# A change to a kernel

A Trainium2 kernel in raw Bass. Each change is traced through the code before it is run; then its result is given, and at the end why.

## The inputs

From the reference program:

~~~python
D_MODEL = 1024
BATCH = 1
SEQ = 1024
DEPTH = 1
MLA_HEADS = 8
MLA_Q_LORA = 256
MLA_KV_LORA = 128
MLA_NOPE_DIM = 64
MLA_ROPE_DIM = 32
MLA_V_DIM = 64
ROPE_THETA = 10000.0
Q_BLOCK = 128
SC_DIM = 256
SC_WIDTH = 3
SSD_HEADS = 4
SSD_HEAD_DIM = 64
SSD_GROUPS = 2
SSD_STATE = 128
SSD_CONV_WIDTH = 4
SSD_CHUNK = 128
FFN_DIM = 2816
FFN_CONV_WIDTH = 3
NORM_EPS = 1e-6
MLA_QK_DIM = MLA_NOPE_DIM + MLA_ROPE_DIM
MLA_OUT = MLA_HEADS * MLA_V_DIM
SSD_DIM = SSD_HEADS * SSD_HEAD_DIM
SSD_CONV_DIM = SSD_DIM + 2 * SSD_GROUPS * SSD_STATE
SSD_IN = SSD_DIM + SSD_CONV_DIM + SSD_HEADS
IN_WIDTHS = (MLA_Q_LORA, MLA_KV_LORA, MLA_ROPE_DIM, SC_DIM, SC_DIM, SC_DIM, SSD_IN)
IN_SPLITS = tuple(int(v) for v in np.cumsum(IN_WIDTHS)[:-1])
D_IN = sum(IN_WIDTHS)
D_MIX = MLA_OUT + SC_DIM + SSD_DIM
N_HEADS_A = 4
HEAD_DIM_A = 64
W_A = N_HEADS_A * 2 * HEAD_DIM_A
N_HEADS_B = 4
HEAD_DIM_B = D_MODEL // 8
W_B = N_HEADS_B * HEAD_DIM_B
CONV_W = 4
MLSTM_CHUNK = 64
EPS = 1e-6
def setup_inputs(seed=0):
    out = dict(first_inputs(seed))
    for name, value in second_inputs(seed + 1).items():
        if name != "x":
            out[name + "_2"] = value
    return out
def setup_inputs(seed=0):
    import zlib
    import numpy as np
    out = dict(_drawn_inputs(seed))
    spreads = {}
    factors = {'norm_ffn_pre': 2.82,
     'norm_ffn_post': 11.037,
     'mla_q_norm': 8.0,
     'mla_kv_norm': 8.0,
     'ssd_conv_b': 7.781,
     'ssd_dt_bias': 22.368,
     'ssd_norm': 30.112,
     'norm_a_2': 111.666,
     'norm_b_2': 96.828,
     'ssd_a_log': 8.0,
     'ffn_conv_b': 4.972,
     'norm_post_2': 13.955}
    for name, (base, spread) in spreads.items():
        noise = np.random.default_rng([zlib.crc32(name.encode()), seed]).standard_normal(out[name].shape)
        drawn = base * np.exp(spread * noise) if base else spread * noise
        out[name] = __import__('jax').numpy.asarray(drawn.astype(out[name].dtype))
    for name, factor in factors.items():
        out[name] = (out[name] * factor).astype(out[name].dtype)
    return out
~~~

## The kernel

This version passes the check below. Parts that the changes do not touch are left out, as marked.

~~~python
from contextlib import ExitStack, contextmanager
import numpy as np
import concourse.bass as bass
from concourse import mybir
ALU = mybir.AluOpType
ACT = mybir.ActivationFunctionType
AX = mybir.AxisListType
F32 = mybir.dt.float32
F32R = mybir.dt.float32r
BF16 = mybir.dt.bfloat16
I32 = mybir.dt.int32
P = 128
S = 1024
# ... lines 14 to 16 left out
HALF = 512
# ... lines 18 to 37 left out
    at, out = 0, {}
# ... lines 39 to 56 left out
SPLIT0, _ = starts(SPLITS)
VECTORS = [("norm_mix_pre", 8), ("norm_mix_post", 8), ("norm_ffn_pre", 8), ("norm_ffn_post", 8),
           ("norm_pre_2", 8), ("norm_post_2", 8), ("mla_q_norm", 2), ("mla_kv_norm", 1),
# ... lines 60 to 66 stand in the diff
def program(nc, wts, x_in, pos, vec_in, sq_in, aug_in, lam_in, y_out):
    spill = nc.dram_tensor("x_spill", (P, KT * S), F32).ap()
    with ExitStack() as ctx:
# ... lines 70 to 72 left out
        def at(name, kb, shape, dt=F32):
            return nc.alloc_sbuf_tensor_at(name, shape, dt, offset=base + int(kb * KB))
# ... lines 75 to 77 left out
        RAW = at("RAW", 32, [P, KT, S])
# ... lines 79 to 81 left out
        WH = at("WH", 136, [P, 2, KT * P], F32R)
        WL = at("WL", 144, [P, 2, KT * P], F32R)
# ... lines 84 to 86 left out
        vec = at("vec", 204, [P, NVEC])
        cols = at("cols", 204 + 1.25, [P, 16])
# ... lines 89 to 92 left out
        assert NVEC * 4 <= 1.25 * KB
        ident, ones, below, rope_sum = (sqf[:, n, :] for n in range(4))
        aheadf = at("aheadf", 152, [P, P])
# ... lines 96 to 102 stand in the diff
        AB = at("AB", 0, [P, 2, S])
        EX = at("EX", 8, [P, 2, S])
        DD = at("DD", 16, [P, 2, 2, HALF])
        PP = at("PP", 152, [P, 2, 2, HALF])
        STATE = at("STATE", 170, [P, 2, P // 2])
        LEFT = at("LEFT", 169.25, [P, 2, 4])
        PAST = at("PAST", 169.375, [P, 2])
        BT = at("BT", 60, [P, 4, P])
        XS = at("XS", 62, [P, 4, P])
# ... lines 112 to 114 left out
        DIAG = at("DIAG", 168, [P, S])
        TABR = RAW[:, 6, :]
        ANG = RAW[:, 4, :]
# ... lines 118 to 124 stand in the diff
        KNH = at("KNH", 24, [P, 1, S], F32R)
        KNL = at("KNL", 28, [P, 1, S], F32R)
        QOP = at("QOP", 88, [P, 2, 2, S])
# ... lines 128 to 131 left out
        GH = at("GH", 172, [P, 2, S], F32R)
        GL = at("GL", 180, [P, 2, S], F32R)
# ... lines 134 to 144 left out
        DV = at("DV", 20, [P, TT, P])
        NQ = at("NQ", 164, [P, S])
        NK = at("NK", 168, [P, S])
# ... lines 148 to 157 stand in the diff
        MX = at("MX", 12, [P, S])
        MVT, MV = DVT, DV
        MSUM = at("MSUM", 26, [P, HALF])
        MH = at("MH", 28, [P, S])
        MR = [NQ, NK]
        MC = [at("MCQ", 196, [P, S]), at("MCK", 200, [P, S])]
# ... lines 164 to 207 left out
        ssd_rows, sel_set = sem("ssd_rows"), sem("sel_set")
# ... lines 209 to 231 left out
        gate_rows, m_sel = sem("gate_rows"), sem("m_sel")
# ... lines 233 to 247 left out
        def v(name, k=0):
            return vec[:, VEC0[name] + k:VEC0[name] + k + 1]
# ... lines 250 to 256 left out
            def psum(self, k):
                return PG[:, self.slot(k), :]
# ... lines 259 to 264 left out
            def free(self, k):
                return g_free[self.slot(k)]
# ... lines 267 to 269 left out
        class Steps:
            def __init__(self, eng, semaphore):
                self.eng, self.sem, self.n, self.off = eng, semaphore, 0, 0
            def __call__(self, ins):
                ins.then_inc(self.sem, 1)
# ... lines 275 to 289 left out
            def psum(self, k):
                return (PTf, POf)[k % 2]
# ... lines 292 to 295 left out
            def free(self, k):
                return p_free[k % 2]
# ... lines 298 to 300 left out
        def down_bank(wide, g, k):
            def bank(m):
                return (wide, 2 * (m // 4) + m % 2) if m % 4 < 2 else (g, k + 2 * (m // 4) + m % 2)
# ... lines 304 to 307 left out
        DIFF_WIDE = FFN_WIDE + 2 + 4 * (FFN_PAIRS - 2)
# ... lines 309 to 346 left out
        def halves(m):
            return slice((m % 2) * HALF, (m % 2 + 1) * HALF)
        class Halves:
# ... lines 350 to 352 left out
            def bank(self, m):
                return PG[:, 1, halves(m)]
            def free(self, m):
                return hb_free[m % 2]
# ... lines 357 to 365 left out
        def _(sp):
            sp.dma_start(vec[:, :], vec_in).then_inc(const_in, 16)
# ... lines 368 to 380 left out
        def _(pool):
# ... lines 382 to 385 left out
            def split_part(i, n, q, reused=True):
                slot, part = n % 2, halves(q)
# ... lines 388 to 391 left out
                pool.tensor_tensor(WH[:, slot, part], WR[:, slot, part], zero[:, :].to_broadcast([P, HALF]),
                                   ALU.add).then_inc(w_hi, 1)
                pool.wait_ge(w_hi, 4 * i + (2 * n + q + 1))
                pool.tensor_tensor(WL[:, slot, part], WR[:, slot, part], WH[:, slot, part].bitcast(F32),
                                   ALU.subtract).then_inc(w_split, 1)
# ... lines 397 to 399 left out
            def add_rows(i, j):
# ... lines 401 to 408 left out
                pool.tensor_tensor(out, MP[:, j % 2, a:], prior, ALU.add).then_inc(m_rows, 1)
# ... lines 410 to 455 left out
        def _(pe):
# ... lines 457 to 586 left out
                turn(g.psum(t), RAW[:, t, :]).then_inc(g_ready, 1)
            norm("mix_pre")
            def mixer_rows(grp, hh, wide, k):
# ... lines 590 to 596 stand in the diff
                pe.wait_ge(xbc_ready, (1, 4)[grp])
                wide.before(pe, k)
                turn(wide.psum(k), XBC[:, grp, :]).then_inc(p_ready, 1)
            def turn_b(grp):
                pe.wait_ge(xbc_ready, (2, 5)[grp])
                Wide(4 * grp + 2).wait_free(pe, 0)
                for t in range(4):
                    m = pe.transpose(PT[:, 0, t * P:(t + 1) * P], XBC[:, 2 + grp, t * P:(t + 1) * P], ident)
# ... lines 605 to 682 left out
            def beside(half):
# ... lines 684 to 688 left out
                elif half == 9:
                    pe.wait_ge(ssd_rows, 1)
                    turn(Wide(0).psum(0), DR).then_inc(p_ready, 1)
# ... lines 692 to 844 left out
            def down(banks, u, pair, i=0, stride=0):
                pe.wait_ge(f_lo, 2 * pair + 2)
                for m in range(DOWN):
                    if m % 2 == 0:
                        slot = unit("ffn", u + m // 4, i, stride, (m % 4) // 2)
                    bank, k = banks(m)
# ... lines 851 to 854 left out
                    last.then_inc(bank.done, 1)
            def down_part(h, m, x):
# ... lines 857 to 861 left out
                for c in range(2):
                    b = 4 * (m % 2) + 2 * x + c
                    w = slice(b * P, (b + 1) * P)
                    ins = pe.matmul(last_bank(n), WH[:, slot, w], hi[:, c, halves(h)],
                                    start=x == 0 and c == 0, stop=False)
                    if c == 0 and x == (h == 0 and m in (1, 2, 3)):
                        ins.then_inc(w_used[1 - m % 2], 1)
                    pe.matmul(last_bank(n), WH[:, slot, w], lo[:, c, halves(h)], start=False, stop=False)
                    ins = pe.matmul(last_bank(n), WL[:, slot, w], hi[:, c, halves(h)], start=False,
                                    stop=x == 1 and c == 1)
                if x == 1:
                    ins.then_inc(g_ready, 1)
# ... lines 874 to 913 left out
            def fill(hb, stage, unit0, n, i, stride, m0=None):
                u, h, part = n // 4, (n // 2) % 2, n % 2
                slot = unit(stage, unit0 + u, i, stride, part)
                bank = n // 2 if m0 is None else m0 + h
# ... lines 918 to 932 left out
            def turn_halves(hb, m0, src, through=()):
                for m in (m0, m0 + 1):
                    hb.before(pe, m)
                    for b in range(4):
                        t = 4 * (m % 2) + b
                        ins = pe.transpose(hb.bank(m)[:, b * P:(b + 1) * P],
                                           src[:, t * P:(t + 1) * P], ident)
                        if m == m0 and b < len(through):
                            ins.then_inc(through[b], 1)
                    ins.then_inc(hb_ready, 1)
# ... lines 943 to 947 left out
            def diff_head(i, last=False):
# ... lines 949 to 1004 left out
                spread(hb, 8 if last else 10, ones, SQ[:, 0, :])
# ... lines 1006 to 1010 left out
            hb = Halves("mlstm_first")
            for n in range(4):
# ... lines 1013 to 1019 stand in the diff
            def mlstm_head(i, last=False):
                hb = Halves("mlstm", i, ML_HALVES)
                def next_head(start, end):
# ... lines 1023 to 1044 left out
                def row_sums():
                    primed(pe, m_rows, i * TT + TT)
                    pe.matmul(PT[:, 1, :], ones, MSUM[:, :], start=True, stop=True).then_inc(m_used, 1)
# ... lines 1048 to 1119 left out
        def _(act):
# ... lines 1121 to 1175 left out
            for t in range(TT):
# ... lines 1177 to 1179 left out
                act.activation(T[:, t % 2, :], RAW[:, t, :], ACT.Square,
                               accum_out=cols[:, t:t + 1]).then_inc(x_squared, 1)
# ... lines 1182 to 1191 left out
            act.dma_start(POSI[:, :], pos.to_broadcast([P, S])).then_inc(pos_in, 16)
            split("mix_pre", HH)
            def log1p_rows(base, rows, n_dve):
                act.wait_ge(rows_dve, n_dve + 1)
                act.activation(rows[1], rows[1], ACT.Exp, scale=-1.0).then_inc(rows_act, 1)
                act.wait_ge(rows_dve, n_dve + 2)
                act.activation(rows[3], rows[2], ACT.Ln).then_inc(rows_act, 1)
# ... lines 1199 to 1207 left out
            def in_root(name, width, out):
                act.wait_ge(n_sq_used, NORM_TILES0[name] + dict(NORMS)[name])
                act.activation(out, POf, ACT.Sqrt, bias=v("eps"), scale=1.0 / width).then_inc(n_root, 1)
            def spread_copy(wide, k, hh):
                wide.ready(act, k)
                act.activation(AB[:, hh, :], wide.psum(k), ACT.Copy).then_inc(wide.free(k), 1)
            def decays(grp, j):
# ... lines 1215 to 1226 left out
                if j == 0:
                    act.wait_ge(left_set, grp + 1)
                    act.activation(LEFT[:, :, :], LEFT[:, :, :], ACT.Exp).then_inc(left_exp, 1)
# ... lines 1230 to 1252 left out
                act.activation(RAW[:, 4 + j, :], T[:, 0, :], ACT.Copy, scale=v("sc_conv", 3 * j + 2))\
                   .then_inc(in_act, 1)
# ... lines 1255 to 1261 stand in the diff
            for k in (IN_Q, IN_Q + 1):
                g.wait_free(act, k)
# ... lines 1264 to 1332 left out
            for i in range(MLA_HEADS // 2):
                def exp(t, hh):
                    n = mla_group(i, t, hh)
                    act.wait_ge(m_neg, i * (2 * TT) + (2 * t + hh + 1))
                    act.activation(PR[t % 2][:, hh, 0:(t + 1) * P], g.psum(n)[:, 0:(t + 1) * P],
                                   ACT.Exp, bias=cols[:, 2 + hh:3 + hh],
                                   accum_out=cols[:, 4 + hh:5 + hh]).then_inc(m_exp, 1)
# ... lines 1340 to 1397 left out
            def tile(g, k, pair, x):
                tile_no = 2 * pair + x
                for part, buf in ((0, VG), (1, VU)):
                    g.ready(act, k + part)
                    if not (isinstance(tile_no, int) and tile_no == 0):
                        act.wait_ge(f_prod, tile_no)
                    act.activation(buf[:, :], g.psum(k + part), ACT.Identity,
                                   bias=ffn_vec(part, 3, pair, x),
                                   scale=ffn_vec(part, 2, pair, x)).then_inc(f_act, 1)
                    if part == 0:
                        g.wait_free(act, k)
                        act.activation(SG[:, :], VG[:, :], ACT.Silu).then_inc(f_silu, 1)
# ... lines 1410 to 1435 left out
            act.dma_start(lam_sb[:, :], lam_in.to_broadcast([P, 4 * 64])).then_inc(lam_loaded, 16)
# ... lines 1437 to 1454 left out
            for k in range(KT):
                chain_hi(3, k)
# ... lines 1457 to 1465 stand in the diff
            act.activation(cols[:, 8:10], cols[:, 8:10], ACT.Exp).then_inc(lam_exp, 1)
            log1p_rows(1, GROWS, 2)
            wide = Wide(DIFF_WIDE)
            wide.ready(act, 0)
            act.activation(NK[:, :], wide.psum(0), ACT.Copy).then_inc(wide.free(0), 1)
            act.wait_ge(spilled, 16 * (1 + KT // 2))
            act.wait_ge(aug_k, 1)
            for rows, c in ((slice(64, 66), 0), (slice(0, 2), 1)):
                act.dma_start(DQ[rows, c, :], aug_in[0]).then_inc(aug_loaded, 16)
                act.dma_start(DK[rows, c, :], aug_in[1]).then_inc(aug_loaded, 16)
            g.wait_free(act, 1)
            wide.wait_free(act, 0)
# ... lines 1478 to 1481 left out
            act.activation(DVT0, wide.psum(1), ACT.Copy).then_inc(d_v, 1)
            act.wait_ge(d_v, 1)
            act.sem_inc(wide.free(1), 1)
            g.ready(act, 2)
            act.activation(RAW[:, 4, :], g.psum(2), ACT.Silu).then_inc(g.free(2), 1)
            def diff_head(i, last=False):
                hb = Halves("diff", i, DIFF_HALVES)
                def exp(t, c):
                    act.wait_ge(d_neg, i * diff_neg(TT - 1, 1) + diff_neg(t, c))
                    act.activation(DP[:, t % 2, c, 0:(t + 1) * P], diff_scores(t, c), ACT.Exp,
                                   bias=cols[:, 4 + 2 * (t % 2) + c:5 + 2 * (t % 2) + c],
# ... lines 1493 to 1506 left out
                def next_half(m):
# ... lines 1508 to 1514 left out
                    act.activation(out, hb.bank(m), fn).then_inc(hb.free(m), 1)
# ... lines 1516 to 1556 left out
            def gate_rows_spread(hb, m0, head, read=None):
                for n, (buf, fn, done) in enumerate(((MN, ACT.Copy, m_mn), (ME, ACT.Exp, m_me))):
                    if n == 1 and read is not None:
                        act.wait_ge(m_den, read)
                    for m in (m0 + 2 * n, m0 + 2 * n + 1):
                        hb.ready(act, m)
                        act.activation(buf[:, halves(m)], hb.bank(m), fn).then_inc(done, 1)
# ... lines 1564 to 1572 left out
            for m in range(2):
                hb.ready(act, m)
                act.activation(MO[:, halves(m)], hb.bank(m), ACT.Sigmoid).then_inc(hb.free(m), 1)
# ... lines 1576 to 1580 left out
            def mlstm_head(i, last=False):
# ... lines 1582 to 1612 left out
                for j in range(TT):
# ... lines 1614 to 1618 left out
                    if j < TT - 1:
                        acol = ACOL[:, j, i:i + 1] if last else ACOL[:, j, bass.ds(i, 1)]
                        m = act.activation(MD[:, j % 2, (j + 1) * P:], MN[:, (j + 1) * P:], ACT.Exp,
                                           bias=acol)
# ... lines 1623 to 1655 left out
                else:
                    for m in (14, 15):
                        hb.ready(act, m)
                        act.activation(MO[:, halves(m)], hb.bank(m), ACT.Sigmoid).then_inc(hb.free(m), 1)
# ... lines 1660 to 1711 left out
        def _(dve):
# ... lines 1713 to 1729 left out
            def split(name, make, lo):
                t0, n = SPLIT0[name], dict(SPLITS)[name]
                def low(k):
# ... lines 1733 to 1741 left out
                    dve.tensor_tensor(lo[:, k, :], raw, HI[name][:, k, :].bitcast(F32),
                                      ALU.subtract).then_inc(s_lo, 1)
# ... lines 1744 to 1760 left out
            def add_square(n, k):
                dve.wait_ge(sq_new, n + 1)
                primed(dve, sq_sum, n)
                dve.tensor_tensor(SQ[:, 0, :], SQ[:, 0, :], T[:, k, :], ALU.add).then_inc(sq_sum, 1)
# ... lines 1765 to 1769 left out
            def add_half(stage, m):
# ... lines 1771 to 1773 left out
                dve.tensor_tensor(SUM[:, cut], SUM[:, cut], half_square(m), ALU.add).then_inc(sq_sum, 1)
# ... lines 1775 to 1780 left out
            def chain_residual(j, k, vname):
# ... lines 1782 to 1786 left out
                dve.tensor_tensor(X[:, k, cut], X[:, k, cut], chain_t(j, k), ALU.add).then_inc(c_x, 1)
# ... lines 1788 to 1794 left out
            def chain_low(j, k):
                cut = halves(j)
                dve.wait_ge(c_hi, KT * j + (k + 1))
                dve.tensor_tensor(HL[:, k, cut], chain_tn(j, k), HH[:, k, cut].bitcast(F32),
                                  ALU.subtract).then_inc(c_lo, 1)
# ... lines 1800 to 1803 left out
            def taps(g, k, out, weights, then):
                for d, w in enumerate(weights, 1):
                    ins = dve.scalar_tensor_tensor(out[:, d:], g.psum(k)[:, 0:S - d], w, out[:, d:],
# ... lines 1807 to 1809 left out
                    else:
                        ins.then_inc(g.free(k), 1)
# ... lines 1812 to 1820 left out
            factors("mix_pre", cols[:, 0:TT], SQ[:, 0, :]).then_inc(n_sq, 1)
# ... lines 1822 to 1824 left out
            def softplus(rows, raw, bias, n_act):
                x0, y, u, l, s = rows[0:5]
                if raw is not None:
                    step(dve.tensor_scalar(x0, raw, bias, None, ALU.add))
                dve.scalar_tensor_tensor(y, x0, -1.0, x0, ALU.mult, ALU.max).then_inc(rows_dve, 1)
                dve.wait_ge(rows_act, n_act + 1)
                dve.tensor_scalar(u, y, 1.0, None, ALU.add).then_inc(rows_dve, 1)
                step(dve.tensor_scalar(s, y, -0.25, 1.0 / 3.0, ALU.mult, ALU.add))
                step(dve.tensor_tensor(s, s, y, ALU.mult))
                step(dve.tensor_scalar(s, s, -0.5, None, ALU.add))
                step(dve.tensor_tensor(s, s, y, ALU.mult))
                step(dve.tensor_scalar(s, s, 1.0, None, ALU.add))
                step(dve.tensor_tensor(s, s, y, ALU.mult))
                dve.wait_ge(rows_act, n_act + 2)
                step(dve.tensor_tensor(s, s, l, ALU.subtract))
                step(dve.tensor_scalar(u, y, 1.0 / 64, None, ALU.is_lt))
                step(dve.tensor_tensor(s, s, u, ALU.mult))
                step(dve.tensor_tensor(l, l, s, ALU.add))
                step(dve.scalar_tensor_tensor(x0, x0, 0.0, l, ALU.max, ALU.add))
# ... lines 1844 to 1854 left out
            def table():
# ... lines 1856 to 1859 left out
                dve.tensor_tensor(DR[64:128, :], DR[64:128, :], RAW[64:128, 6, :], ALU.mult)\
                   .then_inc(krot_t, 1)
            def normed(name, tiles, vname, roots):
                dve.wait_ge(n_root, NORM_INDEX[name] + 1)
                step(dve.reciprocal(roots, roots))
                for n, k in enumerate(tiles):
# ... lines 1866 to 1888 stand in the diff
                for hh in range(2):
                    c = 2 * grp + hh
                    (Wide(4 * grp), Wide(4 * grp + 2))[hh].wait_free(dve, 1 - hh)
                    blocks = [x[:, hh, :].rearrange("p (t n) -> p t n", t=TT) for x in (EX, AB)]
                    step(dve.tensor_tensor(blocks[0], blocks[1],
                                           NAC[:, :, c:c + 1].to_broadcast([P, TT, P]), ALU.add))
                    dve.scalar_tensor_tensor(blocks[0], blocks[0], 0.0, below_blocks, ALU.min, ALU.add)\
                       .then_inc(dd_ready, 1)
                for hh in range(2):
                    c = 2 * grp + hh
                    dve.tensor_scalar(PAST[:, hh:hh + 1], AB[:, hh, HALF - 1:HALF], -1.0, None, ALU.mult)
                    ins = dve.tensor_scalar(LEFT[:, hh, :], NAC[:, 0:4, c], AB[:, hh, HALF - 1:HALF], None,
                                            ALU.add)
                ins.then_inc(left_set, 1)
            def by_tile(x):
                return x.rearrange("p (t n) -> p t n", t=TT)
            def tokens_set(grp, wide, k):
                wide.ready(dve, k)
                turned = by_tile(wide.psum(k))
                for hh in range(2):
                    c = 2 * grp + hh
                    ins = dve.tensor_tensor(XD[:, :, hh, :],
# ... lines 1911 to 1914 left out
                    else:
                        ins.then_inc(ssd_x, 1)
                dve.wait_ge(ssd_x, grp + 1)
                dve.sem_inc(wide.free(k), 1)
# ... lines 1919 to 1923 left out
            def output_half(grp, h):
                cut = halves(h)
                dve.wait_ge(pv_used, 16 * grp + 8 * h + 8)
                dve.scalar_tensor_tensor(YS[:, grp, cut], XBC[:, grp, cut], v("ssd_d", grp), PO[:, h, :],
                                         ALU.mult, ALU.add).then_inc(ssd_acc, 1)
# ... lines 1929 to 1941 left out
            def left_tokens(grp):
                dve.wait_ge(left_exp, grp + 1)
                for hh in range(2):
                    half = slice(hh * 64, (hh + 1) * 64)
                    ins = dve.tensor_tensor(XS[:, :, half], XD[:, 0:4, hh, :],
                                            LEFT[:, hh, :].rearrange("p (t a) -> p t a", a=1)
                                            .to_broadcast([P, 4, 64]), ALU.mult)
                ins.then_inc(xs_ready, 1)
# ... lines 1950 to 1980 left out
            conv(0)
            wide = Wide(0)
# ... lines 1983 to 1989 stand in the diff
            for k in range(3):
                dve.sem_inc(s_raw, 1)
# ... lines 1992 to 2033 left out
            factors("ssd", cols[:, TT:2 * TT], DIAG[:, :]).then_inc(ssd_factor, 1)
# ... lines 2035 to 2127 left out
            def tile(g, k, pair, x):
                tile_no = 2 * pair + x
                for part, buf in ((0, VG), (1, VU)):
                    dve.wait_ge(f_act, 2 * tile_no + (part + 1))
                    g.ready(dve, k + part)
                    taps(g, k + part, buf, [ffn_vec(part, 2 - d, pair, x) for d in (1, 2)], None)
                g.wait_free(dve, k + 1)
                dve.wait_ge(f_silu, tile_no + 1)
                if not (isinstance(tile_no, int) and tile_no == 0):
                    dve.wait_ge(f_lo, tile_no)
                dve.tensor_tensor(PRD[:, :], SG[:, :], VU[:, :], ALU.mult).then_inc(f_prod, 1)
            def low(pair, x, hi=GH, lo=GL):
                tile_no = 2 * pair + x
                dve.wait_ge(f_hi, tile_no + 1)
                dve.tensor_tensor(lo[:, x, :], PRD[:, :], hi[:, x, :].bitcast(F32),
                                  ALU.subtract).then_inc(f_lo, 1)
            def accumulate(banks):
                for m in range(KT):
                    bank, k = banks(m)
                    bank.ready(dve, k)
                    dve.tensor_tensor(RAW[:, m, :], RAW[:, m, :], bank.psum(k), ALU.add)\
                       .then_inc(bank.free(k), 1)
                for m in range(KT - 4, KT):
                    bank, k = banks(m)
                    bank.wait_free(dve, k)
# ... lines 2153 to 2211 left out
            for k in range(KT):
                chain_norm(3, k, "norm_pre_2")
# ... lines 2214 to 2220 stand in the diff
            dve.reduce_sum(cols[:, 8:10], lam4[:, :, 0, :], AX.X).then_inc(lam_prod, 1)
            dve.wait_ge(spilled, 16 * (1 + KT // 2))
# ... lines 2223 to 2226 left out
            step(dve.tensor_tensor(cols[:, 8:9], cols[:, 8:9], cols[:, 9:10], ALU.subtract))
            dve.tensor_scalar(cols[:, 14:15], cols[:, 8:9], LAM_INIT, -1.0, ALU.add, ALU.mult)\
# ... lines 2229 to 2245 left out
            def gate_sums():
                step(dve.tensor_scalar(GROWS[2], GROWS[0], -1.0, None, ALU.mult))
                step(dve.memset(GROWS[1], 1.0))
                step(dve.tensor_tensor_scan(GROWS[3], GROWS[1], GROWS[2], 0.0,
                                            ALU.mult, ALU.add))
                step(dve.tensor_tensor(GROWS[5], GROWS[5], GROWS[3], ALU.subtract))
# ... lines 2252 to 2267 stand in the diff
                        ins.then_inc(m_sel, 1)
            class DiffHead:
# ... lines 2270 to 2272 left out
                def maxima(self, t):
# ... lines 2274 to 2276 left out
                    dve.reduce_max(cols[:, b:b + 2], both, AX.X, negate=True).then_inc(d_neg, 1)
# ... lines 2278 to 2294 left out
                def tile(self, t):
                    if t < 4:
                        self.maxima(t)
                    else:
                        self.maximum(t, 0)
                    if t:
                        self.normalise(t - 1)
                    if t >= 4:
                        self.maximum(t, 1)
                    if t in (1, 3):
                        hb = self.hb
                        hb.ready(dve, t // 2)
                        dve.tensor_copy(NQ[:, halves(t // 2)], hb.bank(t // 2))\
                           .then_inc(hb.free(t // 2), 1)
# ... lines 2309 to 2331 left out
            def turned_halves(hb, m0, out):
                for m in (m0, m0 + 1):
                    hb.ready(dve, m)
                    dve.tensor_copy(out[:, 4 * (m % 2):4 * (m % 2) + 4, :],
                                    hb.bank(m).rearrange("p (t n) -> p t n", t=4))\
# ... lines 2337 to 2340 left out
            ROTATED = 3
            gate_sums()
# ... lines 2343 to 2350 stand in the diff
                    head.tile(t)
                head.normalise(TT - 1)
                head.next_operands()
                follower = DiffHead(i + 1)
# ... lines 2355 to 2364 left out
            def mlstm_taps(head, n):
                dve.wait_ge(m_conv, 2 * head + (n + 1))
                for d in (1, 2, 3):
                    c = VEC0["ml_conv"] + 4 * n + 3 - d
                    w = (vec[:, c:c + 1] if isinstance(head, int) else vec[:, bass.ds(8 * head + c, 1)])
                    ins = dve.scalar_tensor_tensor(MC[n][:, d:], MR[n][:, 0:S - d], w, MC[n][:, d:],
# ... lines 2371 to 2373 left out
                    else:
                        ins.then_inc(m_taps, 1)
            def exponents(head):
# ... lines 2377 to 2380 left out
                step(dve.tensor_tensor(blocks[0], blocks[1], acol.to_broadcast([P, TT, P]), ALU.add))
                dve.scalar_tensor_tensor(blocks[0], blocks[0], 0.0, below_blocks, ALU.min, ALU.add)\
# ... lines 2383 to 2385 left out
            turned_halves(Halves("mlstm_first"), 2, MV)
            dve.sem_inc(m_vop, 1)
# ... lines 2388 to 2396 stand in the diff
            class LstmHead:
                def __init__(self, i, last=False):
                    self.i, self.last = i, last
                    self.index = ((lambda n: slice(i + n, i + n + 1)) if last else
                                  (lambda n: bass.ds(i + n, 1)))
# ... lines 2402 to 2467 left out
            def merge_tile(g, k, n, tile_no):
# ... lines 2469 to 2478 left out
                dve.tensor_tensor(RAW[:, at_tile, :], MA[:, :], MS2[n][:, :], ALU.add).then_inc(g_done, 1)
# ... lines 2480 to 2500 left out
            for t in range(TT):
                g.ready(dve, t)
                dve.scalar_tensor_tensor(XT[:, t, :], g.psum(t), cols[:, t:t + 1], XT[:, t, :],
                                         ALU.mult, ALU.add).then_inc(g.free(t), 1)
_VECTORS_P = ("norm_mix_pre", "norm_mix_post", "norm_ffn_pre", "norm_ffn_post", "norm_pre_2",
              "norm_post_2", "mla_q_norm", "mla_kv_norm", "ssd_norm")
def _blocks(w, columns):
    out = np.zeros((len(columns), P, KT, P), w.dtype)
    for u, c in enumerate(columns):
        part = w[:, c].reshape(w.shape[0] // P, P, len(c))
        out[u, :, :part.shape[0], :len(c)] = part.transpose(1, 0, 2)
    return out
def _weights(a):
# ... lines 2514 to 2518 left out
    for j in range(2):
        order += [tile(c + j * P), tile(h + j * P), tile(416 + j * P)]
# ... lines 2521 to 2527 stand in the diff
    units = [parts]
    wq, wkv = a["mla_w_q_up"][0], a["mla_w_kv_up"][0]
    mla = np.zeros((4, P, KT, P), wq.dtype)
    heads = wkv.reshape(P, MLA_HEADS, 2, NOPE)
    mla[0] = heads.transpose(0, 2, 1, 3).reshape(P, KT, P)
    for n in range(MLA_HEADS):
        q = n * QK_DIM
        cols = list(range(q, q + 96)) + list(range(q + 80, q + 96)) + list(range(q + 64, q + 80))
# ... lines 2536 to 2550 left out
    last = down[(FFN - 4 * P):].reshape(4, P, 4, 2, P)
    units += [last.transpose(2, 1, 3, 0, 4).reshape(4, P, KT, P)] * 2
# ... lines 2553 to 2560 stand in the diff
    for n in range(ML_HEADS):
        units.append(_blocks(w2, [tile(2048 + part * 512 + n * P) for part in (0, 1, 2, 4)]))
        if n:
            units.append(np.zeros((ML_UNITS - 5, P, KT, P), w2.dtype))
        units.append(_blocks(w2, [tile(2048 + 3 * 512 + n * P)]))
    wa, wb = a["w_a_2"][0], a["w_b_2"][0]
    gates = lambda m: _blocks(w2, [tile(4616 + m * P), tile(5640 + m * P)])
# ... lines 2568 to 2574 left out
def _vectors(a):
    out = np.zeros((P, NVEC), np.float32)
    def put(name, k, column, at=0):
        out[at:at + len(column), VEC0[name] + k] = column
    for name in _VECTORS_P:
        for k, column in enumerate(a[name][0].reshape(-1, P)):
            put(name, k, column)
    for j in range(2):
        for i in range(3):
            put("sc_conv", 3 * j + i, a["sc_conv_w"][0, i, j * P:(j + 1) * P])
    for j in range(6):
# ... lines 2586 to 2593 stand in the diff
        for part in range(2):
            at = part * FFN + t * P
# ... lines 2596 to 2603 stand in the diff
                at = part * 512 + n * P
                put("ml_conv", 8 * n + 4 * part + i, a["conv_qk_2"][0, i, at:at + P])
        put("norm_a", n, a["norm_a_2"][0, n * P:(n + 1) * P])
        put("norm_b", n, a["norm_b_2"][0, n * P:(n + 1) * P])
    freq = (1.0 / 10000.0 ** (np.arange(0, ROPE, 2) / ROPE)).astype(np.float32)
    put("inv_freq", 0, np.tile(freq, 4), 64)
    put("phase", 0, np.full(32, np.pi / 2, np.float32), 64)
    put("turn", 0, np.full(32, 0.25, np.float32), 64)
# ... lines 2612 to 2617 stand in the diff
    rope_sum = ((columns >= 64) & (rows >= 64) & (rows % 32 == columns % 32)).astype(np.float32)
    ahead = np.where(columns > rows, np.float32(-1e30), np.float32(0))
    made = {"ident": rows == columns, "ones": np.ones((P, P)), "below": np.where(rows > columns, np.float32(-1e30), np.float32(0)),
            "rope_sum": rope_sum, "ahead": ahead}
    return np.stack([made[n].astype(np.float32) for n in SQUARES], axis=1)
def _aug_rows():
    t = np.arange(S, dtype=np.float32)
# ... lines 2625 to 2647 left out
~~~

## The check

Each version is built for the chip and then run in the instruction-level simulator with its race detector on. The run must end, and the outputs must be finite and agree with the reference within bounds. A version can fail by a data race, a semaphore race, a deadlock, NaN or inf, wrong values, a read of memory that it has not written, or a refusal by the build. The simulator fills memory that was never written with NaN and refuses most reads of bytes that still belong to an earlier tile.

## Change 1, to the kernel above

~~~diff
--- before.py
+++ after.py
@@ -60,7 +60,7 @@
            ("ssd_norm", 2), ("sc_conv", 2 * 3), ("ssd_conv", 6 * 5), ("dt_bias", 1), ("a_log", 1),
            ("ssd_d", 2), ("ffn_conv", FT * 2 * 4), ("gate_bias", 1), ("ml_conv", ML_HEADS * 2 * 4),
            ("norm_a", 4), ("norm_b", 4), ("inv_freq", 1), ("phase", 1), ("turn", 1), ("sign", 1),
-           ("eps", 1)]
+           ("eps", 1), ("low_rows", 1)]
 VEC0, NVEC = starts(VECTORS)
 CONVOLVED = [0, 2, 4, 1, 3, 5]
 SQUARES = ["ident", "ones", "below", "rope_sum", "ahead"]
@@ -96,7 +96,8 @@
         ZS = at("ZS", 172, [P, 2, S])
         XBC = at("XBC", 180, [P, 6, S])
         DR = RAW[:, 3, :]
-        selA = [at("selA0", 168, [P, P]), at("selA1", 168.5, [P, P])]
+        DRR = at("DRR", 32 + 12, [P, S], F32R)
+        selA = [at("selA0", 168, [P, P], F32R), at("selA1", 168.5, [P, P], F32R)]
         DTC = at("DTC", 169, [P, TT, SSD_HEADS])
         NAC = at("NAC", 169.125, [P, TT, SSD_HEADS])
         XD = at("XD", 24, [P, TT, 2, P // 2])
@@ -118,7 +119,8 @@
         KK = RAW[:, 5, :]
         KR = RAW[:, 3, :]
         POSI = at("POSI", 32 + 28, [P, S], I32)
-        ROWS = at("ROWS", 0, [4, 5, S])
+        ROWS = at("ROWS", 0, [8, 5, S])
+        ROWT = at("ROWT", 8, [8, S], F32R)
         SQY = EX
         QNH = at("QNH", 64, [P, 2, S], F32R)
         QNL = at("QNL", 72, [P, 2, S], F32R)
@@ -148,10 +150,11 @@
         DO = at("DO", 28, [P, S])
         DP = at("DP", 172, [P, 2, 2, S])
         DPT = at("DPT", 188, [P, TT, HALF])
-        GR = at("GR", 156, [P, S])
-        GROWS = [RAW[0:4, n, :] for n in (0, 1, 2, 3, 6, 7)]
+        GR = at("GR", 156, [P, S], F32R)
+        GROWS = [RAW[0:8, n, :] for n in (0, 1, 2, 3, 6, 7)]
+        GHIGH = at("GHIGH", 32 + 4, [8, S], F32R)
         ACOL = at("ACOL", 24, [P, TT, ML_HEADS])
-        selM = at("selM", 25, [P, 2, P])
+        selM = at("selM", 25, [P, 2, P], F32R)
         MQ = at("MQ", 0, [P, S])
         MK = at("MK", 4, [P, S])
         MO = at("MO", 8, [P, S])
@@ -590,7 +593,7 @@
                 pe.wait_ge(sel_set, 2 * grp + hh + 1)
                 wide.before(pe, k)
                 for h in range(2):
-                    m = pe.matmul(wide.psum(k)[:, halves(h)], selA[hh][:, :], DR[:, halves(h)],
+                    m = pe.matmul(wide.psum(k)[:, halves(h)], selA[hh][32:40, :], DRR[32:40, halves(h)],
                                   start=True, stop=True)
                 m.then_inc(p_ready, 1)
             def mixer_tokens(grp, wide, k):
@@ -1013,7 +1016,7 @@
                 fill(hb, "mlstm", 4, n, 0, 0)
             turn_halves(hb, 2, MVT)
             pe.wait_ge(gate_rows, 1)
-            turn_halves(hb, 4, GR)
+            turn_halves(hb, 4, GR[:, :].bitcast(F32))
             pe.wait_ge(m_sel, 1)
             spread(hb, 6, selM[:, 0, :], GR)
             spread(hb, 8, selM[:, 1, :], GR)
@@ -1255,7 +1258,7 @@
             g = Groups("in")
             in_copy(IN_DT, RAW[:, 3, :])
             in_copy(IN_Q, RAW[:, 0, :])
-            act.activation(cols[0:4, 0:1], vec[0:4, VEC0["a_log"]:VEC0["a_log"] + 1], ACT.Exp)\
+            act.activation(cols[0:8, 0:1], vec[0:8, VEC0["a_log"]:VEC0["a_log"] + 1], ACT.Exp)\
                .then_inc(rows_act, 1)
             log1p_rows(0, [ROWS[:, n, :] for n in range(5)], 0)
             in_copy(IN_Q + 1, RAW[:, 1, :])
@@ -1457,9 +1460,9 @@
             g = Groups("diff")
             g.ready(act, 0)
             gb = VEC0["gate_bias"]
-            act.activation(GROWS[5], g.psum(0)[0:4, :], ACT.Identity, bias=vec[0:4, gb:gb + 1])
-            act.activation(GROWS[0], g.psum(0)[32:36, :], ACT.Identity,
-                           bias=vec[32:36, gb:gb + 1]).then_inc(g.free(0), 1)
+            act.activation(GROWS[5], g.psum(0)[0:8, :], ACT.Identity, bias=vec[0:8, gb:gb + 1])
+            act.activation(GROWS[0], g.psum(0)[32:40, :], ACT.Identity,
+                           bias=vec[32:40, gb:gb + 1]).then_inc(g.free(0), 1)
             g.ready(act, 1)
             act.activation(NQ[:, :], g.psum(1), ACT.Copy).then_inc(g.free(1), 1)
             act.wait_ge(lam_prod, 1)
@@ -1866,23 +1869,29 @@
                     dve.scalar_tensor_tensor(RAW[:, k, :], RAW[:, k, :], v(vname, n), roots,
                                              ALU.mult, ALU.mult).then_inc(n_done, 1)
                 dve.wait_ge(n_done, NDONE[name])
+            def high_and_low(rows, high, out):
+                step(dve.tensor_copy(high, rows))
+                return dve.scalar_tensor_tensor(out, high.bitcast(F32), v("low_rows")[0:8], rows,
+                                                ALU.mult, ALU.add)
             def time_rows():
                 Groups("in").wait_free(dve, IN_DT)
                 db = VEC0["dt_bias"]
-                softplus([ROWS[:, n, :] for n in range(5)], RAW[0:4, 3, :], vec[0:4, db:db + 1], 1)
-                step(dve.tensor_copy(DR[0:4, :], ROWS[:, 0, :]))
+                softplus([ROWS[:, n, :] for n in range(5)], RAW[0:8, 3, :], vec[0:8, db:db + 1], 1)
+                step(dve.tensor_copy(DR[0:8, :], ROWS[:, 0, :]))
                 dve.wait_ge(rows_act, 1)
-                step(dve.tensor_scalar(ROWS[:, 1, :], ROWS[:, 0, :], cols[0:4, 0:1], -1.0, ALU.mult, ALU.mult))
+                step(dve.tensor_scalar(ROWS[:, 1, :], ROWS[:, 0, :], cols[0:8, 0:1], -1.0, ALU.mult, ALU.mult))
                 step(dve.memset(ROWS[:, 2, :], 1.0))
-                dve.tensor_tensor_scan(DR[32:36, :], ROWS[:, 2, :], ROWS[:, 1, :], 0.0, ALU.mult, ALU.add)\
-                   .then_inc(ssd_rows, 1)
+                step(dve.tensor_tensor_scan(ROWS[:, 3, :], ROWS[:, 2, :], ROWS[:, 1, :], 0.0,
+                                            ALU.mult, ALU.add))
+                high_and_low(ROWS[:, 3, :], ROWT[:, :], DRR[32:40, :]).then_inc(ssd_rows, 1)
                 dve.wait_ge(ssd_rows, 1)
             def select_heads(grp):
                 for hh in range(2):
                     c = 2 * grp + hh
                     if grp:
                         (Wide(0), Wide(2))[hh].ready(dve, 1 - hh)
-                    dve.tensor_copy(selA[hh][:, :], ident[:, 32 + c:33 + c].to_broadcast([P, P]))\
+                    dve.tensor_tensor(selA[hh][:, :], ident[:, 32 + c:33 + c].to_broadcast([P, P]),
+                                      ident[:, 36 + c:37 + c].to_broadcast([P, P]), ALU.add)\
                        .then_inc(sel_set, 1)
             below_blocks = below.rearrange("p (a n) -> p a n", a=1).to_broadcast([P, TT, P])
             def exponents_set(grp):
@@ -1983,7 +1992,9 @@
             wide.ready(dve, 0)
             turned = by_tile(wide.psum(0))
             step(dve.tensor_copy(DTC[:, :, :], turned[:, :, 0:4]))
-            dve.tensor_scalar(NAC[:, :, :], turned[:, :, 32:36], -1.0, None, ALU.mult)\
+            step(dve.tensor_copy(NAC[:, :, :], turned[:, :, 36:40]))
+            dve.scalar_tensor_tensor(NAC[:, :, :], turned[:, :, 32:36], -1.0, NAC[:, :, :],
+                                     ALU.mult, ALU.subtract)\
                .then_inc(wide.free(0), 1)
             wide.wait_free(dve, 0)
             normed("kv", (2,), "mla_kv_norm", T[:, 0, :])
@@ -2214,7 +2225,7 @@
                 if k:
                     chain_low(3, k - 1)
             chain_low(3, KT - 1)
-            step(dve.memset(GR[:, :], 0.0))
+            step(dve.memset(GR[:, :].bitcast(F32), 0.0))
             dve.wait_ge(lam_loaded, 16)
             lam4 = lam_sb[:, :].rearrange("p (a b n) -> p a b n", a=2, b=2)
             step(dve.tensor_tensor(lam4[:, :, 0, :], lam4[:, :, 0, :], lam4[:, :, 1, :], ALU.mult))
@@ -2252,16 +2263,20 @@
             def gate_scan():
                 step(dve.tensor_tensor_scan(GROWS[4], GROWS[5], GROWS[5], 0.0,
                                             ALU.max, ALU.max))
+            def gate_inputs():
+                step(high_and_low(GROWS[5], GHIGH[:, :], GR[64:72, :]))
             def gate_maxima():
-                step(dve.tensor_copy(GR[64:68, :], GROWS[5]))
-                step(dve.tensor_scalar(GR[0:4, :], GROWS[4], -1.0, None, ALU.mult))
-                step(dve.tensor_tensor(GROWS[3], GROWS[3], GROWS[4], ALU.add))
-                dve.tensor_scalar(GR[32:36, :], GROWS[3], -1.0, None, ALU.mult).then_inc(gate_rows, 1)
+                step(dve.scalar_tensor_tensor(GROWS[3], GROWS[3], -1.0, GROWS[4], ALU.mult, ALU.subtract))
+                step(dve.tensor_scalar(GROWS[4], GROWS[4], -1.0, None, ALU.mult))
+                step(high_and_low(GROWS[4], GHIGH[:, :], GR[0:8, :]))
+                high_and_low(GROWS[3], GHIGH[:, :], GR[32:40, :]).then_inc(gate_rows, 1)
             def select(head):
                 for n in range(2):
                     c = 32 * n
-                    col = (ident[:, c:c + 1] if isinstance(head, int) else ident[:, bass.ds(head + c, 1)])
-                    ins = dve.tensor_copy(selM[:, n, :], col.to_broadcast([P, P]))
+                    high, low = ((ident[:, x:x + 1] if isinstance(head, int) else ident[:, bass.ds(head + x, 1)])
+                                 for x in (c, c + 4))
+                    ins = dve.tensor_tensor(selM[:, n, :], high.to_broadcast([P, P]),
+                                            low.to_broadcast([P, P]), ALU.add)
                     if n == 0:
                         step(ins)
                     else:
@@ -2343,8 +2358,9 @@
             DiffHead(0).tile(0)
             gate_scan()
             DiffHead(0).tile(1)
+            gate_inputs()
+            DiffHead(0).tile(2)
             gate_maxima()
-            DiffHead(0).tile(2)
             with step.loop(0, DIFF_HEADS - 1, 3 * TT + 2 + 1 + 3) as i:
                 head = DiffHead(i)
                 for t in range(ROTATED, TT):
@@ -2388,9 +2404,10 @@
             hb = Halves("mlstm_first")
             for m in (4, 5):
                 hb.ready(dve, m)
-                dve.tensor_copy(ACOL[:, 4 * (m % 2):4 * (m % 2) + 4, :],
-                                hb.bank(m).rearrange("p (t n) -> p t n", t=4)[:, :, 64:68])\
-                   .then_inc(hb.free(m), 1)
+                part = ACOL[:, 4 * (m % 2):4 * (m % 2) + 4, :]
+                turned = hb.bank(m).rearrange("p (t n) -> p t n", t=4)
+                step(dve.tensor_copy(part, turned[:, :, 64:68]))
+                dve.tensor_tensor(part, turned[:, :, 68:72], part, ALU.add).then_inc(hb.free(m), 1)
             hb.wait_free(dve, 4)
             hb.wait_free(dve, 5)
             exponents(0)
@@ -2521,7 +2538,8 @@
     parts = _blocks(w_in, [o if o is not None else [] for o in order])
     odd = w_in.reshape(KT, P, -1).transpose(1, 0, 2)
     kr = 384
-    parts[0, :, :, 0:4] = odd[:, :, 2208:2212]
+    for at in (0, 4):
+        parts[0, :, :, at:at + 4] = odd[:, :, 2208:2212]
     parts[0, :, :, 64:96] = odd[:, :, kr:kr + 32]
     parts[0, :, :, 96:112] = odd[:, :, kr + 16:kr + 32]
     parts[0, :, :, 112:128] = odd[:, :, kr:kr + 16]
@@ -2553,8 +2571,9 @@
     w2 = a["w_in_2"][0]
     gates = np.zeros((1, P, KT, P), w2.dtype)
     g8 = w2[:, 4608:4616].reshape(KT, P, 8).transpose(1, 0, 2)
-    gates[0, :, :, 0:4] = g8[:, :, 0:4]
-    gates[0, :, :, 32:36] = g8[:, :, 4:8]
+    for at in (0, 4):
+        gates[0, :, :, at:at + 4] = g8[:, :, 0:4]
+        gates[0, :, :, 32 + at:36 + at] = g8[:, :, 4:8]
     heads = _blocks(w2, [tile(part * 512 + n * P) for n in range(4) for part in range(4)])
     units += [gates, heads[0:3]] * 2
     units.append(heads[3:])
@@ -2586,8 +2605,9 @@
         for i in range(4):
             put("ssd_conv", 5 * j + i, a["ssd_conv_w"][0, i, j * P:(j + 1) * P])
         put("ssd_conv", 5 * j + 4, a["ssd_conv_b"][0, j * P:(j + 1) * P])
-    put("dt_bias", 0, a["ssd_dt_bias"][0])
-    put("a_log", 0, a["ssd_a_log"][0])
+    for at in (0, 4):
+        put("dt_bias", 0, a["ssd_dt_bias"][0], at)
+        put("a_log", 0, a["ssd_a_log"][0], at)
     for j in range(2):
         put("ssd_d", j, np.repeat(a["ssd_d"][0, 2 * j:2 * j + 2], 64))
     for t in range(FT):
@@ -2596,8 +2616,9 @@
             for i in range(3):
                 put("ffn_conv", 8 * t + 4 * part + i, a["ffn_conv_w"][0, i, at:at + P])
             put("ffn_conv", 8 * t + 4 * part + 3, a["ffn_conv_b"][0, at:at + P])
-    put("gate_bias", 0, a["b_if_2"][0, 0:4])
-    put("gate_bias", 0, a["b_if_2"][0, 4:8], 32)
+    for at in (0, 4):
+        put("gate_bias", 0, a["b_if_2"][0, 0:4], at)
+        put("gate_bias", 0, a["b_if_2"][0, 4:8], 32 + at)
     for n in range(ML_HEADS):
         for part in range(2):
             for i in range(4):
@@ -2612,6 +2633,7 @@
     put("sign", 0, np.ones(P, np.float32))
     put("sign", 0, -np.ones(16, np.float32), 96)
     put("eps", 0, np.full(P, EPS, np.float32))
+    put("low_rows", 0, -np.ones(4, np.float32), 4)
     return out
 def _squares():
     rows, columns = np.indices((P, P))
~~~

### Trace

1. Hunks in order.
 - `VECTORS` gains `low_rows`.
 - `DRR` (44 KB, F32R), and `selA` becomes F32R.
 - `ROWS` grows to 8 partitions; `ROWT` at 8 KB.
 - `GR` becomes F32R, `GROWS` gets 8 rows, `GHIGH` at 36 KB, `selM` becomes F32R.
 - `mixer_rows` contracts partitions 32:40 only.
 - `turn_halves(hb, 4, ...)` reads a bitcast `GR`.
 - ACT's `a_log` Exp and the two gate Identity activations cover 8 rows.
 - `high_and_low`, a longer `time_rows`, summed selectors in `select_heads`, two-part `NAC`.
 - Memset of `GR` through F32; new `gate_inputs`, new `gate_maxima`, summed `select`.
 - `gate_maxima` moves behind `tile(2)`; `ACOL` from two column groups.
 - Host side: duplicated weight columns, biases, `a_log`, and -1 in `low_rows` rows 4:8.

2. Vector space. `assert NVEC * 4 <= 1.25 * KB` allows 320 columns. The entries are 48 for six norms of 8, then 2+1+2+6+30+1+1+2 = 45 (93). With FFN_DIM 2816, FT is 22 and `ffn_conv` has 176 (269). Then 1+32+4+4+4 (314), `eps` (315), `low_rows` (316). That is 1264 bytes against 1280, so the assert holds.

3. The arithmetic of `high_and_low`. `high` is the rows written to an F32R tile. Then `out = high * low_rows + rows`. For partitions 0:4 `low_rows` is 0 from `np.zeros`, so out is the row itself, rounded again on the F32R write, which is high. For 4:8 it is -1, so out is rows minus high, the low part. Partitions 4:8 must therefore hold copies of 0:4. The host supplies them: `parts[0, :, :, at:at + 4]` for 0 and 4, `gates` at 0, 4, 32 and 36, and `put(..., at)` for both bias vectors and `a_log`. The copies pass through the same instructions, so they are equal.

4. `time_rows`. Each row of `ROWS` is 4 KB, so `ROWT` at 8 KB is `ROWS[:, 2, :]`. Is that row still live? Its ones feed the scan, and the scan is inside `step(...)` before the copy to `ROWT` starts. The scan writes `ROWS[:, 3, :]`, whose Ln from ACT was consumed after `dve.wait_ge(rows_act, n_act + 2)` in `softplus`. The high write is stepped as well, so the last instruction reads finished data. All its SBUF inputs start at partition 0, so the different-quadrant hang that the Trainium skill's VectorE page describes does not apply; the output at partition 32 is no input. `ssd_rows` is raised by this last writer and reader. Closed.

5. Who writes `DRR[32:40]` before the PE reads? `DRR` is at 32+12 KB, and `RAW[:, 3, :]` is 3*4 KB into `RAW` at 32, so the bytes are the same. `pe.wait_ge(ssd_rows, 1)` precedes `turn(Wide(0).psum(0), DR)` in `beside(9)`. Rows 36:64 of DR come from the full-partition `in_copy(IN_DT, RAW[:, 3, :])`, so the transpose meets no unwritten bytes. Partitions 4:8 come from the widened `DR[0:8, :]` copy.

6. `mixer_rows`: both operands are `[32:40]`, both F32R, starting at a legal row-tile partition. N is 512 per half, one bank. `selA[hh]` has ones in rows 32+c and 36+c with c at most 3, so row 39 is the last, inside the slice. The result is high plus low. Could a different row tile share the bank and collide? The new matmuls share one row tile and go to different halves; the earlier use of the bank is ended by `wide.before(pe, k)` or by waits ahead of the call. Closed on those waits, which are partly left out.

7. `NAC`. Columns 36:40 are copied under `step`, then `turned[32:36] * -1 - NAC` gives -(high) - low. There is one PSUM input and one SBUF input, so the one-PSUM-tensor limit is kept. `wide.free` is raised by the last PSUM reader. The diagonal of the decays needs `AB + NAC` near 0 even for large sums: the matmul adds the same high and low that `NAC` adds, so the two agree. Closed.

8. Gate rows. `g.psum(0)[32:40, :]` to `GROWS[0]` is an ACT move from partitions 32:40 to 0:8, the former shape widened. `GHIGH` at 36 KB is `RAW[0:8, 1, :]`, which is `GROWS[1]`. Is `GROWS[1]` still needed? Its last printed read is the scan in `gate_sums`, which is stepped; `gate_scan` touches only `GROWS[4]` and `GROWS[5]`. `gate_inputs` follows `gate_scan`, so the reuse is free on DVE. Whether another engine writes RAW tile 1 while `tile(1)` and `tile(2)` run rests on left-out lines.

9. `gate_maxima` values. Formerly row 32 held -(G3+G4); now `G3 * -1 - G4`, the same. That is done before `GROWS[4]` is negated, so the order is right. `GR[0:8]` gets -G4 as before. The second `high_and_low` overwrites `GHIGH` only after the first is stepped. The last write raises `gate_rows`; the writes to `GR[64:72]` and `GR[0:8]` were stepped earlier by the same engine, so `pe.wait_ge(gate_rows, 1)` covers them.

10. The move behind `tile(2)`. Does it hold up a waiter? The printed wait on `gate_rows` is PE's, after the first pair of mLSTM `turn_halves`, and `tile(2)`'s own increments now come earlier. The extra steps lie outside `step.loop(0, DIFF_HEADS - 1, 3 * TT + 2 + 1 + 3)`; `select` still steps once, for n = 0, so a per-iteration count is unchanged. No cycle appears.

11. `select`: ones at rows head and head+4 for n = 0, 32+head and 36+head for n = 1; for head 3 these are 3, 7, 35, 39. Rows 64:72 of `GR` are multiplied by 0, and all remaining rows are 0 from the memset, so no NaN enters. Both generator items read `ident` with static or `bass.ds` offsets.

12. Dtypes. `GR` is filled by a memset through `bitcast(F32)` and then used as an F32R moving operand over 128 partitions. Would the build refuse bytes whose writer was F32? Zero is exact in both dtypes, and the data rows are written under the F32R name. The Trainium skill does not say that a producer check exists. `selM` and `GR` are both F32R, as `spread` would need; its body is left out. This one stays open as a build risk.

13. `ACOL`: columns 64:68 are copied under `step`, then `turned[68:72] + part` in place, one PSUM input, with `hb.free(m)` on the last reader. `GR[:, :].bitcast(F32)` keeps the transpose in fp32 against the fp32 `ident`. Closed.

14. Weighing. Space, lifetimes, ordering and the high/low algebra all close on printed lines. The riskiest new access is `GHIGH` over `GROWS[1]`, closed by the stepped scan in `gate_sums`; next is the F32 memset under an F32R operand, a possible refusal with no printed rule behind it. The forecast is a pass.

Verdict before the run: it passes the check (chance of passing: 77 in 100).

### Result

The version read memory that it had not written, or went out of bounds.

~~~text
RuntimeError: Attempt to read data for sbuf tensor RAW_50 (id: 7) accessed memory that's potentially conflicting with
  - DRR_68 (line 74, 
~~~

## Trying a fix

The message, cut after "line 74,", says that a read through `RAW_50` met bytes that conflict with `DRR_68`; 74 is the line given for `DRR_68`, the allocation in `at`. `DRR` sits at 32 + 12 KB, exactly `RAW[:, 3, :]`, so the two names share bytes. `in_copy` fills tile 3 through `RAW`; then `high_and_low` writes `DRR[32:40, :]`. PE waits for `ssd_rows`, and a read of all 128 partitions through `RAW` then includes rows that now belong to `DRR`. The separate allocation sets it off. The repair tried here gives both dtypes one tensor. Rows of `ROWT` and `GHIGH` have no printed later read under the covered name, so they stay.

~~~diff
--- before.py
+++ after.py
@@ -97,5 +97,5 @@
         XBC = at("XBC", 180, [P, 6, S])
         DR = RAW[:, 3, :]
-        DRR = at("DRR", 32 + 12, [P, S], F32R)
+        DRR = DR.bitcast(F32R)
         selA = [at("selA0", 168, [P, P], F32R), at("selA1", 168.5, [P, P], F32R)]
         DTC = at("DTC", 169, [P, TT, SSD_HEADS])
~~~

The scan rows are still rounded and multiplied as F32R, but the write, the matmul and the transpose now all name `RAW`, so no row changes owner. Space and counts are unchanged. The new risk is a build refusal of an F32R view whose tensor also has F32 writers; `GR` already mixes a F32 memset with F32R use. `GHIGH` over tile 1 may still conflict on left-out lines, and later numeric faults may have been hidden. Chance of passing: 73 in 100.

The patched version was refused by the build.

~~~text
DOES NOT COMPILE: [INTERNAL_ERROR] [NCC_INLA001] Unhandled exception with message: === BIR verification failed ===
Reason: Instruction output is consumed by FP32r matmult I-955 but is not rounded to FP32r
Instruction: I-147
Opcode: DMACopy
Instruction Source: (DMACopy: I-147)Source Kernel "kernel:"File "kernel.py",line 374
Output index: 0
Argument AP:
Access Pattern: [[8192,128],[1,1024]]
Offset: 0
Memory Location: {RAW_50}@SB<0,49280>(128x32768)#Internal DebugInfo: <RAW_50||[128, 8, 1024]>
[cut]
~~~

### A second try, on top of the first

The run shows that the first try's ownership cause stands unrefuted but that its patch fell short: the build names `RAW_50` as input of FP32r matmul I-955 and rejects DMACopy I-147, offset 0, 1024 elements, which is tile 0. `DRR` used tile 3, so the rule reaches every writer of the tensor. An F32R view of `RAW` is impossible, while a separate name conflicts with a read through `RAW`. The SSD matmul over these bytes must be F32, which makes its F32R lines the fault. An F32 output would leave rows 0:4 unrounded and count the low part twice; rounding both parts into `ROWT`, then copying them to `DR`, avoids that. The F32 memset of `GR` is the same slip, so zeros are written there as F32R.

~~~diff
--- before.py
+++ after.py
@@ -97,6 +97,5 @@
         XBC = at("XBC", 180, [P, 6, S])
         DR = RAW[:, 3, :]
-        DRR = DR.bitcast(F32R)
-        selA = [at("selA0", 168, [P, P], F32R), at("selA1", 168.5, [P, P], F32R)]
+        selA = [at("selA0", 168, [P, P]), at("selA1", 168.5, [P, P])]
         DTC = at("DTC", 169, [P, TT, SSD_HEADS])
         NAC = at("NAC", 169.125, [P, TT, SSD_HEADS])
@@ -594,5 +593,5 @@
                 wide.before(pe, k)
                 for h in range(2):
-                    m = pe.matmul(wide.psum(k)[:, halves(h)], selA[hh][32:40, :], DRR[32:40, halves(h)],
+                    m = pe.matmul(wide.psum(k)[:, halves(h)], selA[hh][32:40, :], DR[32:40, halves(h)],
                                   start=True, stop=True)
                 m.then_inc(p_ready, 1)
@@ -1884,5 +1883,6 @@
                 step(dve.tensor_tensor_scan(ROWS[:, 3, :], ROWS[:, 2, :], ROWS[:, 1, :], 0.0,
                                             ALU.mult, ALU.add))
-                high_and_low(ROWS[:, 3, :], ROWT[:, :], DRR[32:40, :]).then_inc(ssd_rows, 1)
+                step(high_and_low(ROWS[:, 3, :], ROWT[:, :], ROWT[:, :]))
+                dve.tensor_copy(DR[32:40, :], ROWT[:, :].bitcast(F32)).then_inc(ssd_rows, 1)
                 dve.wait_ge(ssd_rows, 1)
             def select_heads(grp):
@@ -2226,5 +2226,6 @@
                     chain_low(3, k - 1)
             chain_low(3, KT - 1)
-            step(dve.memset(GR[:, :].bitcast(F32), 0.0))
+            step(dve.tensor_tensor(GR[:, :], ident[:, 0:1].to_broadcast([P, S]),
+                                   ident[:, 0:1].to_broadcast([P, S]), ALU.subtract))
             dve.wait_ge(lam_loaded, 16)
             lam4 = lam_sb[:, :].rearrange("p (a b n) -> p a b n", a=2, b=2)
~~~

`RAW` then feeds no FP32r matmul, and both transpose and SSD matmul read bytes written under that name. Rows 32:36 hold the rounded high part and 36:40 the low part, so the sums keep their meaning. One more stepped DVE instruction lies outside every printed loop. The `GR` zeros come from finite `ident` values. Remaining risks are a conflict over `GHIGH` on left-out lines and numeric error in the F32R gate rows; neither outweighs the closed fault. Chance of passing: 77 in 100.

The patched version passed the check.

The run confirms that SSD rows with one name and F32 operands pass; nothing was run on a chip. The patch cures the conflict and keeps the 32:40 contraction, but gives up the F32R mixer matmul, for which the split of the scan rows was made; the gate rows keep their F32R matmuls. "The F32 memset of `GR` is the same slip" is not borne out: the failing version, built before it ran, had that memset. "impossible" is too strong: the build refused the one view tried. "must be F32" and "the rule reaches every writer of the tensor" are too strong as well: an F32R tensor on bytes that no `RAW` read covers was not tried, and the message names one writer, in tile 0.

## Why change 1 failed

The deciding rule comes from the stated check: the simulator refuses most reads of bytes that still belong to an earlier tile. Before the change the tile had one name for the scan's write, the transpose and the matmul. Which read was refused is not printed.

The first try brought in a second rule, stated by the build: what an FP32r matmul consumes must be rounded to FP32r. It was applied to a copy into tile 0, although the view covered tile 3. `DRR` had kept `RAW` clear of that rule, and before the change the matmul was F32.

On a chip, not run, the bytes and the `ssd_rows` order would serve the transpose as intended, so the printed code shows only the checker objecting to the failing version.

The trace in hindsight. Step 5 went wrong. It set down that "the bytes are the same" and closed on `pe.wait_ge(ssd_rows, 1)` and on every partition having been written. It assumed that a write under one name may be read under another. It also said that rows 36:64 come from `in_copy`, but the new `DRR[32:40, :]` write had replaced rows 36:40 with low parts.

Step 8 tested `GHIGH` over `GROWS[1]` by its last printed read and by order, not by name. No run shows a fault there, and the patched version passed with `GHIGH` as it was.

Step 12 asked the right kind of question, about the writers of an F32R operand, but for `GR` only. The failing version was built before its run, so by the stated order the build did not refuse the F32 memset. The build did refuse the first try's view `DR.bitcast(F32R)`. The diff's `GR[:, :].bitcast(F32)` goes the other way, from F32R to F32; the memset writes through it and a transpose reads through it.

Step 14 named `GHIGH` as riskiest and missed `DRR`. Its claim that everything closes "on printed lines" is also false, since steps 6 and 8 rest in part on lines left out. The 316 columns of step 2 recount correctly.

To carry over. When a change lays a new `at(...)` tensor over part of a live tensor, look for every later read through the old name: this checker refuses most such reads of bytes that a write through the new name has covered and no write through the old name has since replaced, even when order and bytes are right. Before turning the new tensor into an F32R view for a matmul, look at the old tensor's other writers too, since the build may refuse unrounded ones even in another tile.
